# A change to a kernel

A Trainium2 kernel in Tile for eight cores. Each change is traced through the code before it is run; then its result is given, and at the end why.

## The inputs

From the reference program:

~~~python
D_MODEL = 1024
BATCH = 1
SEQ = 1024
DEPTH = 1
HEAD_DIM = 64
BLK = 128
A_GROUPS = ((128, 1), (512, 4), (2048, 16))
A_HEADS = 4
B_Q_HEADS = 8
B_KV_HEADS = 2
B_WINDOW = 128
C_HEADS = 4
N_BRANCH = 3
NUM_BUCKETS = 32
MAX_DISTANCE = max(w for w, _ in A_GROUPS)
D_FF = 4 * D_MODEL
CONV_WIDTH = 3
EPS = 1e-6
A_WIDTH = A_HEADS * HEAD_DIM
B_WIDTH = B_Q_HEADS * HEAD_DIM
C_WIDTH = C_HEADS * HEAD_DIM
B_GROUP = B_Q_HEADS // B_KV_HEADS
N_A_GROUP_HEADS = len(A_GROUPS) * A_HEADS
N_BIAS_HEADS = N_A_GROUP_HEADS + B_Q_HEADS
A_QKV_COLS = 3 * N_A_GROUP_HEADS * HEAD_DIM
B_Q_COLS = B_WIDTH
B_KV_COLS = 2 * B_KV_HEADS * HEAD_DIM
C_QKV_COLS = 3 * C_WIDTH
GATE_COLS = N_BRANCH * D_MODEL
OFF_B_Q = A_QKV_COLS
OFF_B_KV = OFF_B_Q + B_Q_COLS
OFF_C = OFF_B_KV + B_KV_COLS
OFF_GATE = OFF_C + C_QKV_COLS
IN_COLS = OFF_GATE + GATE_COLS
SCALE = HEAD_DIM ** -0.5
kernel_name = 'hybrid_dilated_swa_stickbreak_convffn'
_drawn_inputs = setup_float32
def setup_float32(seed: int = 0) -> dict:
    key = jax.random.key(0)
    ks = jax.random.split(key, 17)
    def nrm(k, shape, scale):
        return jax.random.normal(k, shape, jnp.float32) * scale
    def gain(k):
        return 1.0 + nrm(k, (DEPTH, D_MODEL), 0.1)
    return {
        'x': nrm(ks[0], (BATCH, SEQ, D_MODEL), 1.0),
        'rel_bias': nrm(ks[1], (NUM_BUCKETS, N_BIAS_HEADS), 0.5),
        'attn_pre_norm': gain(ks[2]),
        'w_in': nrm(ks[3], (DEPTH, D_MODEL, IN_COLS), D_MODEL ** -0.5),
        'b_gate': nrm(ks[4], (DEPTH, N_BRANCH, D_MODEL), 0.1),
        'sinks': nrm(ks[5], (DEPTH, B_Q_HEADS), 0.5),
        'w_br_a': nrm(ks[6], (DEPTH, A_WIDTH, D_MODEL), A_WIDTH ** -0.5),
        'w_br_b': nrm(ks[7], (DEPTH, B_WIDTH, D_MODEL), B_WIDTH ** -0.5),
        'w_br_c': nrm(ks[8], (DEPTH, C_WIDTH, D_MODEL), C_WIDTH ** -0.5),
        'w_out': nrm(ks[9], (DEPTH, D_MODEL, D_MODEL), D_MODEL ** -0.5),
        'attn_post_norm': gain(ks[10]),
        'ffn_pre_norm': gain(ks[11]),
        'w_up': nrm(ks[12], (DEPTH, D_MODEL, 2 * D_FF), D_MODEL ** -0.5),
        'conv_w': nrm(ks[13], (DEPTH, CONV_WIDTH, 2 * D_FF), CONV_WIDTH ** -0.5),
        'conv_b': nrm(ks[14], (DEPTH, 2 * D_FF), 0.02),
        'w_down': nrm(ks[15], (DEPTH, D_FF, D_MODEL), D_FF ** -0.5),
        'ffn_post_norm': gain(ks[16]),
    }
def setup_float32(seed=0):
    import zlib
    import numpy as np
    out = dict(_drawn_inputs(seed))
    spreads = {}
    factors = {'sinks': 8.0, 'conv_b': 3.48}
    for name, (base, spread) in spreads.items():
        noise = np.random.default_rng([zlib.crc32(name.encode()), seed]).standard_normal(out[name].shape)
        drawn = base * np.exp(spread * noise) if base else spread * noise
        out[name] = __import__('jax').numpy.asarray(drawn.astype(out[name].dtype))
    for name, factor in factors.items():
        out[name] = (out[name] * factor).astype(out[name].dtype)
    return out
def setup_inputs():
    return {k: jnp.asarray(v).astype(jnp.bfloat16) for k, v in setup_float32(0).items()}
~~~

## The kernel

This version passes the check below.

~~~python
import numpy as np
import ml_dtypes
from concourse import mybir
import concourse.bass as bass
BF = mybir.dt.bfloat16
F32 = mybir.dt.float32
AF = mybir.ActivationFunctionType
OP = mybir.AluOpType
AX = mybir.AxisListType
GROUPS = [list(range(8))]
NEG = -1e30
EPS = 1e-6
def input_shard_spec():
    return {}
def _bucket(dist):
    nf = np.maximum(dist, 1).astype(np.float32)
    ratio = np.log(nf / np.float32(16)) / np.float32(np.log(2048 / 16)) * np.float32(16)
    large = np.minimum(16 + ratio.astype(np.int32), 31)
    return np.where(dist < 16, dist, large)
def _segment(dists, ok, mult=1):
    n = len(dists)
    m = np.zeros((33, n), np.float32)
    b = _bucket(np.maximum(dists * mult, 0))
    for i in range(n):
        m[b[i] if ok[i] else 32, i] = 1.0
    return m
def _onehots():
    y = np.arange(320)
    ev, od = 2 * (191 - y), 2 * (192 - y) - 1
    win = lambda d, hi: (d >= 0) & (d <= hi)
    segs = [_segment(ev, win(ev, 128)), _segment(od, win(od, 128))]
    z = np.arange(383)
    d1 = 255 - z
    segs.append(_segment(d1, win(d1, 128), 4))
    z = np.arange(255)
    d2 = 127 - z
    segs.append(_segment(d2 // 2, (d2 >= 0) & (d2 % 2 == 0), 16))
    z = np.arange(192)
    e, o = 2 * (127 - z), 2 * (128 - z) - 1
    segs += [_segment(e, win(e, 127)), _segment(o, win(o, 127))]
    offs = np.cumsum([0] + [s.shape[1] for s in segs])
    return np.concatenate(segs, 1), [int(v) for v in offs]
def kernel(tc, ins, outs):
    nc = tc.nc
    P = 128
    bf = ml_dtypes.bfloat16
    onehot, seg = _onehots()
    nx = onehot.shape[1]
    tau = np.concatenate([2 * np.arange(64), 2 * np.arange(64) + 1])
    ident = np.eye(P)
    anti = np.eye(P)[::-1]
    tri = -(tau[:, None] >= tau[None, :]).astype(np.float32)
    cm = np.zeros((2, P, 64), np.float32)
    for par in range(2):
        cm[par] = tau[:, None] < (2 * np.arange(64) + par)[None, :]
    fold = np.tile(np.eye(64), (2, 2))
    consts = np.concatenate([ident, anti, tri, -np.ones((P, P)), fold], 1).astype(bf)
    c_dram = nc.inline_tensor(consts, name="kc_mats")
    oh_dram = nc.inline_tensor(onehot.astype(bf), name="kc_onehot")
    cm_dram = nc.inline_tensor(cm.astype(bf), name="kc_cmask")
    bias_dram = nc.dram_tensor("bias_vecs", [4, nx], BF)
    spid = nc.sync.partition_id()
    sh, sp_ = spid // 2, spid % 2
    gpid = nc.gpsimd.partition_id()
    gh, gp = gpid // 2, gpid % 2
    x = ins["x"][0]
    w_in = ins["w_in"][0].rearrange("(k p) c -> p k c", p=P)
    keep = tc.alloc_tile_pool(name="keep", bufs=1)
    cmat = keep.tile([P, 5 * P], BF, name="cmat")
    xall = keep.tile([P, 8, 1024], BF, name="xall", tag="big")
    wout = keep.tile([P, 8, 1024], BF, name="wout")
    wup = keep.tile([P, 8, 2, 512], BF, name="wup")
    wdown = keep.tile([P, 4, 1024], BF, name="wdown")
    gpost = keep.tile([P, 1024], BF, name="gpost")
    gffn = keep.tile([P, 1024], BF, name="gffn")
    gfin = keep.tile([P, 512], BF, name="gfin")
    xown = keep.tile([P, 1024], BF, name="xown")
    small = keep.tile([P, 35], F32, name="small")
    convwf = small[:, 0:24].rearrange("p (j g f) -> p j g f", j=3, g=2)
    convbf = small[:, 24:32].rearrange("p (g f) -> p g f", g=2)
    got_o = keep.tile([P, 8, 128], BF, name="got_o")
    got_g = keep.tile([P, 8, 3, 128], BF, name="got_g")
    mhalf = keep.tile([P, 1], F32, name="mhalf")
    IDENT, ANTI, TRI, NONES = (cmat[:, i * P:(i + 1) * P] for i in range(4))
    fold = keep.tile([P, P], F32, name="fold")
    front = tc.alloc_tile_pool(name="front", bufs=1)
    watt = front.tile([P, 8, 15, 64], BF, name="watt")
    wgate = front.tile([P, 8, 3, 128], BF, name="wgate")
    hT = front.tile([P, 8, 1024], BF, name="hT")
    hTo = front.tile([P, 8, 512], BF, name="hTo")
    gpre = front.tile([P, 1024], BF, name="gpre")
    oh_sb = front.tile([33, nx], BF, name="oh_sb")
    tbl = front.tile([33, 4], BF, name="tbl")
    cmask = front.tile([P, 64], BF, name="cmask")
    nsink = front.tile([P, 1], F32, name="nsink")
    crow = front.tile([35, P], BF, name="crow")
    relb = front.tile([32, 20], BF, name="relb")
    sink8 = front.tile([P, 8], BF, name="sink8")
    cm2 = front.tile([P, 2, 64], BF, name="cm2")
    bgh = front.tile([P, 3], F32, name="bgh")
    xv = x.rearrange("(n i two) d -> n two i d", n=8, two=2)
    def load_x(i):
        nc.sync.dma_start(out=xall[:, i, :], in_=xv[i])
    def load_cols(dsts, base, step, mult):
        for g, dst in enumerate(dsts):
            nc.sync.dma_start(out=watt[:, :, dst, :],
                              in_=w_in[:, :, bass.ds(base + g * step + mult * 64, 64)])
    warm = front.tile([P, 1], F32, name="warm")
    nc.vector.memset(warm[:], 0.0)
    nc.scalar.activation(warm[:], warm[:], AF.Square)
    nc.scalar.dma_start(out=gpre[:], in_=ins["attn_pre_norm"][0:1, :].to_broadcast([P, 1024]))
    nc.scalar.dma_start(out=cmat[:], in_=c_dram[:, :])
    nc.scalar.dma_start(out=relb[:], in_=ins["rel_bias"][:, :])
    nc.gpsimd.dma_start(out=oh_sb[:], in_=oh_dram[:, :])
    nc.gpsimd.dma_start(out=cm2[:], in_=cm_dram[:, :, :].rearrange("o p c -> p o c"))
    nc.gpsimd.dma_start(out=sink8[:], in_=ins["sinks"][0:1, :].to_broadcast([P, 8]))
    OC = 2304 + 512 + 256
    for i in range(4):
        load_x(i)
    load_cols((6,), 768, 256, sh)
    load_cols((7,), OC + 256, 256, sh)
    for i in range(4, 8):
        load_x(i)
    load_cols((3, ), OC, 256, sh)
    load_cols((2,), 512, 256, sh)
    load_cols((8,), 2304, 64, spid)
    load_cols((9,), 2304 + 512, 64, spid // 4)
    load_cols((10,), 1536, 256, sh)
    load_cols((11,), 2304 + 512 + 128, 64, spid // 4)
    load_cols((12,), OC + 512, 256, sh)
    def late_loads():
        load_cols((0, 1), 0, 256, sh)
        load_cols((4, 5), 1024, 256, sh)
        load_cols((13, 14), 1792, 256, sh)
        nc.sync.dma_start(out=crow[32:35, :], in_=ins["b_gate"][0, :, bass.ds(spid * 128, 128)])
        for br in range(3):
            nc.sync.dma_start(out=wgate[:, :, br, :],
                              in_=w_in[:, :, bass.ds(3840 + (0, 2, 1)[br] * 1024 + spid * 128, 128)])
        for gv in range(2):
            for j in range(3):
                nc.sync.dma_start(out=crow[8 * j + 4 * gv:8 * j + 4 * gv + 4, :], in_=ins["conv_w"][0, j, bass.ds(gv * 4096 + spid * 512, 512)].rearrange("(f p) -> f p", p=P))
            nc.sync.dma_start(out=crow[24 + 4 * gv:28 + 4 * gv, :], in_=ins["conv_b"][0, bass.ds(gv * 4096 + spid * 512, 512)].rearrange("(f p) -> f p", p=P))
    for m in range(3):
        nc.gpsimd.tensor_copy(tbl[0:32, m:m + 1], relb[:, bass.ds(gh + 4 * m, 1)])
    nc.gpsimd.tensor_copy(tbl[0:32, 3:4], relb[:, bass.ds(gpid + 12, 1)])
    nc.vector.memset(tbl[32:33, :], NEG)
    nc.vector.memset(mhalf[:], -0.5)
    pspool = tc.alloc_tile_pool(name="ps", bufs=1, space=bass.MemoryType.PSUM)
    def ps_tr():
        return pspool.tile([P, 1024], BF, name="ps_tr", tag="tr", bufs=2)
    def ps_mm():
        return pspool.tile([P, 512], F32, name="ps_mm", tag="mm", bufs=2)
    def ps_g():
        return pspool.tile([P, 512], F32, name="ps_g", tag="g", bufs=1)
    def ps_s():
        return pspool.tile([P, 512], F32, name="ps_s", tag="s", bufs=2)
    def ps_o():
        return pspool.tile([65, 512], F32, name="ps_o", tag="o", bufs=1)
    bv = front.tile([4, nx], BF, name="bv")
    for c0 in range(0, nx, 512):
        n = min(512, nx - c0)
        pb = ps_s()
        nc.tensor.matmul(pb[0:4, 0:n], lhsT=tbl[0:33, :], rhs=oh_sb[0:33, c0:c0 + n], start=True, stop=True)
        nc.vector.tensor_copy(bv[:, c0:c0 + n], pb[0:4, 0:n])
    nc.sync.dma_start(out=bias_dram[:, :], in_=bv[:])
    h0 = front.tile([P, 3, 2, 64], BF, name="h0")
    h1 = front.tile([P, 256], BF, name="h1")
    h2 = front.tile([P, 128], BF, name="h2")
    hB = front.tile([P, 2, 2, 64], BF, name="hB")
    def hankel(row, off, np_, dims):
        base = bias_dram[row:row + 1, :]
        return bass.AP(tensor=base.tensor, offset=row * nx + off, ap=[[1, np_]] + dims)
    def hankel_dyn(row, off_expr, np_, dims, lim):
        v = bias_dram[row:row + 1, bass.ds(off_expr, lim)]
        return bass.AP(tensor=v.tensor, offset=v.offset, ap=[[1, np_]] + dims)
    nc.sync.dma_start(out=h0[:, :, 0, :], in_=hankel_dyn(0, sp_ * 320, P, [[64, 3], [1, 64]], 319))
    nc.sync.dma_start(out=h0[:, :, 1, :], in_=hankel_dyn(0, 321 - sp_ * 321, P, [[64, 3], [1, 64]], 319))
    nc.sync.dma_start(out=h1[:], in_=hankel(1, seg[2], P, [[1, 256]]))
    nc.sync.dma_start(out=h2[:], in_=hankel(2, seg[3], P, [[1, 128]]))
    sE, sO = seg[4], seg[5]
    nc.sync.dma_start(out=hB[0:64, :, 0, :], in_=hankel(3, sO, 64, [[64, 2], [1, 64]]))
    nc.sync.dma_start(out=hB[0:64, :, 1, :], in_=hankel(3, sE, 64, [[64, 2], [1, 64]]))
    nc.sync.dma_start(out=hB[64:128, :, 0, :], in_=hankel(3, sE, 64, [[64, 2], [1, 64]]))
    nc.sync.dma_start(out=hB[64:128, :, 1, :], in_=hankel(3, sO + 1, 64, [[64, 2], [1, 64]]))
    late_loads()
    def rstd_of(ssq, out):
        nc.vector.tensor_scalar(ssq, ssq, EPS, None, OP.add)
        nc.gpsimd.tensor_tensor(out, ssq, mhalf[:], OP.pow)
    xns = {}
    def norm(i):
        ssq = front.tile([P, 1], F32, name="ssq", tag="ssq", bufs=4)
        rs = front.tile([P, 1], F32, name="rs", tag="rs", bufs=4)
        jk = front.tile([P, 1024], BF, name="junk", tag="junk", bufs=1)
        nc.scalar.activation(jk[:], xall[:, i, :], AF.Square, scale=1.0 / 32, accum_out=ssq[:])
        rstd_of(ssq[:], rs[:])
        xn = front.tile([P, 1024], BF, name="xn", tag="xn", bufs=4)
        nc.vector.tensor_tensor(xn[:], xall[:, i, :], gpre[:], OP.mult)
        nc.vector.tensor_scalar(xn[:], xn[:], rs[:], None, OP.mult)
        xns[i] = xn
    def tposed(i):
        xn = xns.pop(i)
        pt = ps_tr()
        for k in range(8):
            nc.tensor.transpose(pt[:, k * P:(k + 1) * P], xn[:, k * P:(k + 1) * P], IDENT)
        src = pt[:].rearrange("p (k t) -> p k t", k=8)
        (nc.scalar.copy if i % 2 else nc.vector.tensor_copy)(hT[:, :, i * P:(i + 1) * P], src)
        nc.gpsimd.tensor_copy(hTo[:, :, i * 64:(i + 1) * 64], hT[:, :, bass.ds(gp * 64 + i * 128, 64)])
    def norm_tiles(a, b):
        for i in range(a, b):
            norm(i)
            if i > a:
                tposed(i - 1)
        tposed(b - 1)
    qT = {n: front.tile([64, 512], BF, name="qT" + n) for n in ("0", "1", "2", "C")}
    kT = {n: front.tile([64, 512], BF, name="kT" + n) for n in ("1", "2")}
    kTf = {n: front.tile([64, 1024], BF, name="kTf" + n) for n in ("0", "B", "C")}
    qTB = front.tile([64, 1024], BF, name="qTB")
    def wpair(k, a):
        return watt[:, k, a:a + 2, :].rearrange("p a c -> p (a c)")
    def proj_pair(a, own, half, outa, outb, sa=1.0, sb=1.0):
        pm = ps_mm()
        for k in range(8):
            rhs = hTo[:, k, :] if own else hT[:, k, half * 512:(half + 1) * 512]
            nc.tensor.matmul(pm[:], lhsT=wpair(k, a), rhs=rhs, start=(k == 0), stop=(k == 7))
        nc.scalar.activation(outa, pm[0:64, :], AF.Copy, scale=sa)
        if sb == 1.0:
            nc.vector.tensor_copy(outb, pm[64:128, :])
        else:
            nc.vector.tensor_scalar(outb, pm[64:128, :], sb, None, OP.mult)
    hs = lambda t, h: t[:, h * 512:(h + 1) * 512]
    vall = front.tile([P, 8, 3, 65], BF, name="vall")
    v1 = front.tile([P, 4, 65], BF, name="v1")
    v2 = front.tile([P, 4, 65], BF, name="v2")
    def vtile(i):
        pm = ps_g() if i % 2 else ps_mm()
        for k in range(8):
            nc.tensor.matmul(pm[:, 0:192], lhsT=hT[:, k, i * P:(i + 1) * P], rhs=watt[:, k, 10:13, :], start=(k == 0), stop=(k == 7))
        nc.vector.tensor_copy(vall[:, i, :, 0:64], pm[:, 0:192].rearrange("p (a c) -> p a c", a=3))
    send_o = front.tile([P, 8, 128], BF, name="send_o")
    send_g = front.tile([P, 8, 3, 128], BF, name="send_g")
    def slots(a):
        return a.rearrange("p (t s) (h two i) -> p h two t s i", s=2, h=2, two=2)
    def blocks(a):
        return a.rearrange("p (t two s i) -> p two t s i", two=2, s=2, i=32)
    def gates():
        for br in range(3):
            for h in range(2):
                pm = ps_g()
                for k in range(8):
                    nc.tensor.matmul(pm[:], lhsT=wgate[:, k, br, :], rhs=hT[:, k, h * 512:(h + 1) * 512], start=(k == 0), stop=(k == 7))
                    yield
                th = front.tile([P, 512], F32, name="th", tag="th", bufs=2)
                nc.scalar.activation(th[:], pm[:], AF.Tanh, bias=bgh[:, br:br + 1], scale=0.5)
                for par in range(2):
                    nc.gpsimd.tensor_scalar(slots(send_g[:, :, br, :])[:, h, par], blocks(th[:])[:, par], 0.5, 0.5, OP.mult, OP.add)
    gate_steps = gates()
    def pull(n):
        for _ in range(n):
            next(gate_steps, None)
    norm_tiles(0, 4)
    proj_pair(6, False, 0, hs(kTf["0"], 0), hs(kTf["C"], 0))
    proj_pair(8, False, 0, hs(qTB, 0), hs(kTf["B"], 0), 0.125, 1.0)
    norm_tiles(4, 8)
    nc.gpsimd.tensor_copy(cmask[:], cm2[:, bass.ds(gp, 1), :].rearrange("p o c -> p (o c)"))
    nc.gpsimd.tensor_scalar(nsink[:], sink8[:, bass.ds(gpid, 1)], -1.0, None, OP.mult)
    for t in (vall, v1, v2):
        nc.gpsimd.memset(t[:], 1.0)
    proj_pair(6, False, 1, hs(kTf["0"], 1), hs(kTf["C"], 1))
    proj_pair(2, True, 0, qT["2"][:], qT["C"][:], 0.125, 0.125)
    zoff = [0]
    for j in range(8):
        zoff.append(zoff[-1] + 512 - 64 * j)
    hi = front.tile([P, zoff[8]], BF, name="hi")
    lo = front.tile([P, zoff[8]], BF, name="lo")
    for j in range(8):
        n = 512 - 64 * j
        z = ps_mm()
        nc.tensor.matmul(z[:, 0:n], lhsT=kTf["C"][:, j * P:(j + 1) * P], rhs=qT["C"][:, 64 * j:512], start=True, stop=True)
        s = slice(zoff[j], zoff[j] + n)
        spf = front.tile([P, 512], F32, name="spf", tag="spf", bufs=2)
        nc.scalar.activation(spf[:, 0:n], z[:, 0:n], AF.Softplus)
        nc.vector.tensor_tensor(spf[:, 0:64], spf[:, 0:64], cmask[:], OP.mult)
        nc.vector.tensor_copy(hi[:, s], spf[:, 0:n])
        nc.gpsimd.tensor_tensor(lo[:, s], spf[:, 0:n], hi[:, s], OP.subtract)
    proj_pair(0, True, 0, qT["0"][:], qT["1"][:], 0.125, 0.125)
    proj_pair(4, True, 0, kT["1"][:], kT["2"][:])
    proj_pair(8, False, 1, hs(qTB, 1), hs(kTf["B"], 1), 0.125, 1.0)
    for i in range(8):
        vtile(i)
    pc = ps_tr()
    nc.tensor.transpose(pc[:, 0:35], crow[:], IDENT[0:35, 0:35])
    nc.vector.tensor_copy(small[:], pc[:, 0:35])
    for br in range(3):
        o = 32 + (0, 2, 1)[br]
        nc.vector.tensor_scalar(bgh[:, br:br + 1], small[:, o:o + 1], 0.5, None, OP.mult)
    pm = ps_mm()
    hTov = lambda k: hTo[:, k, :]
    for r in range(2):
        for b in range(2):
            u = r * 2 + b
            for k in range(8):
                nc.tensor.matmul(pm[:, u * 64:(u + 1) * 64], lhsT=hTo[:, k, 256 * b + r:256 * b + r + 255:2], rhs=watt[:, k, 13, :], start=(k == 0), stop=(k == 7))
    for u in range(4):
        for k in range(8):
            lhs = hTo[:, k, u:u + 509:4]
            nc.tensor.matmul(pm[:, 256 + u * 64:256 + (u + 1) * 64], lhsT=lhs, rhs=watt[:, k, 14, :], start=(k == 0), stop=(k == 7))
    nc.vector.tensor_copy(v1[:, :, 0:64], pm[:, 0:256].rearrange("p (a c) -> p a c", a=4))
    nc.vector.tensor_copy(v2[:, :, 0:64], pm[:, 256:512].rearrange("p (a c) -> p a c", a=4))
    wbr = keep.tile([P, 8, 1024], BF, name="wbr", tag="big")
    for t in (wbr[0:1, 0, 0:1], wout[0:1, 0, 0:1], wup[0:1, 0, 0, 0:1], wdown[0:1, 0, 0:1], gpost[0:1, 0:1], gffn[0:1, 0:1], gfin[0:1, 0:1], xown[0:1, 0:1]):
        nc.gpsimd.tensor_copy(t, wgate[0:1, 0, 2, 0:1])
    wb = {n: ins["w_br_" + n][0] for n in "abc"}
    nc.sync.dma_start(out=wbr[0:64, 0:4, :], in_=wb["a"].rearrange("(h q) d -> q h d", q=64))
    nc.sync.dma_start(out=wbr[0:64, 4:8, :], in_=wb["c"].rearrange("(h q) d -> q h d", q=64))
    nc.sync.dma_start(out=wbr[64:128, :, :], in_=wb["b"].rearrange("(h q) d -> q h d", q=64))
    nc.sync.dma_start(out=wout[:], in_=ins["w_out"][0].rearrange("(k p) d -> p k d", p=P))
    for t, n in ((gpost, "attn_post_norm"), (gffn, "ffn_pre_norm")):
        nc.sync.dma_start(out=t[:], in_=ins[n][0:1, :].to_broadcast([P, 1024]))
    for h in range(2):
        nc.sync.dma_start(out=xown[h * 64:(h + 1) * 64, :], in_=x[bass.ds(spid * 64 + h * 512, 64), :])
        nc.sync.dma_start(out=gfin[h * 64:(h + 1) * 64, :], in_=ins["ffn_post_norm"][0:1, h * 512:(h + 1) * 512].to_broadcast([64, 512]))
    wu = ins["w_up"][0].rearrange("(k p) c -> p k c", p=P)
    for gv in range(2):
        nc.sync.dma_start(out=wup[:, :, gv, :], in_=wu[:, :, bass.ds(gv * 4096 + spid * 512, 512)])
    nc.sync.dma_start(out=wdown[:], in_=ins["w_down"][0, bass.ds(spid * 512, 512), :].rearrange("(f p) d -> p f d", p=P))
    negm = front.tile([P, 12], BF, name="negm")
    pA = {}
    q1v = lambda t, r, b: t[:, 256 * b + r:256 * b + r + 255:2]
    q2v = lambda t, u: t[:, u:u + 509:4]
    for j in range(4):
        lo_t = max(2 * j - 1, 0)
        nk = (2 * j + 2 - lo_t) * P
        ps = ps_s()
        nc.tensor.matmul(ps[:, 0:nk], lhsT=qT["0"][:, j * P:(j + 1) * P], rhs=kTf["0"][:, lo_t * P:lo_t * P + nk], start=True, stop=False)
        nc.tensor.matmul(ps[:, 0:nk], lhsT=ANTI, rhs=h0[:].rearrange("p a b c -> p (a b c)")[:, 384 - nk:384], start=False, stop=True)
        pull(3)
        nc.vector.tensor_reduce(negm[:, j:j + 1], ps[:, 0:nk], AX.X, OP.max, negate=True)
        pa = front.tile([P, 384], BF, name="pA0", tag="pA0", bufs=4)
        nc.scalar.activation(pa[:, 0:nk], ps[:, 0:nk], AF.Exp, bias=negm[:, j:j + 1])
        pA[j] = (pa, nk, [(vall[:, lo_t + c, 0, :]) for c in range(nk // P)])
    for r in range(2):
        for b in range(2):
            blk = 4 + 2 * r + b
            nk = P * (b + 1)
            ps = ps_s()
            for c in range(b + 1):
                nc.tensor.matmul(ps[:, c * P:(c + 1) * P], lhsT=q1v(qT["1"], r, b), rhs=q1v(kT["1"], r, c), start=True, stop=False)
                nc.tensor.matmul(ps[:, c * P:(c + 1) * P], lhsT=ANTI, rhs=h1[:, 256 - nk + c * P:256 - nk + (c + 1) * P], start=False, stop=True)
            pull(3)
            nc.vector.tensor_reduce(negm[:, blk:blk + 1], ps[:, 0:nk], AX.X, OP.max, negate=True)
            pa = front.tile([P, 256], BF, name="pA1", tag="pA1", bufs=4)
            nc.scalar.activation(pa[:, 0:nk], ps[:, 0:nk], AF.Exp, bias=negm[:, blk:blk + 1])
            pA[blk] = (pa, nk, [v1[:, 2 * r + c, :] for c in range(b + 1)])
    for u in range(4):
        blk = 8 + u
        ps = ps_s()
        nc.tensor.matmul(ps[:, 0:P], lhsT=q2v(qT["2"], u), rhs=q2v(kT["2"], u), start=True, stop=False)
        nc.tensor.matmul(ps[:, 0:P], lhsT=ANTI, rhs=h2[:], start=False, stop=True)
        pull(3)
        nc.vector.tensor_reduce(negm[:, blk:blk + 1], ps[:, 0:P], AX.X, OP.max, negate=True)
        pa = front.tile([P, 128], BF, name="pA2", tag="pA2", bufs=4)
        nc.scalar.activation(pa[:], ps[:, 0:P], AF.Exp, bias=negm[:, blk:blk + 1])
        pA[blk] = (pa, P, [v2[:, u, :]])
    def acols(t, blk):
        if blk < 4:
            return t[:, blk * P:(blk + 1) * P]
        if blk < 8:
            r, b = divmod(blk - 4, 2)
            return t[:, 256 * b + r:256 * b + r + 255:2]
        u = blk - 8
        return t[:, u:u + 509:4]
    negB = front.tile([P, 8], F32, name="negB")
    lB = front.tile([P, 8], F32, name="lB")
    eB = front.tile([P, 8], F32, name="eB")
    pB = front.tile([P, 8, 256], BF, name="pB")
    hBf = hB[:].rearrange("p a b c -> p (a b c)")
    for i in range(0, 8, 2):
        ps = ps_s()
        for o in range(2):
            t = i + o
            lo_t = max(t - 1, 0)
            nk = (t + 1 - lo_t) * P
            dst = ps[:, o * 256 + 256 - nk:o * 256 + 256]
            nc.tensor.matmul(dst, lhsT=qTB[:, t * P:(t + 1) * P], rhs=kTf["B"][:, lo_t * P:lo_t * P + nk], start=True, stop=False)
            nc.tensor.matmul(dst, lhsT=ANTI, rhs=hBf[:, 256 - nk:256], start=False, stop=True)
        pull(3)
        if i == 0:
            nc.vector.tensor_reduce(negB[:, 0:1], ps[:, 128:256], AX.X, OP.max, negate=True)
            nc.vector.tensor_reduce(negB[:, 1:2], ps[:, 256:512], AX.X, OP.max, negate=True)
        else:
            nc.vector.tensor_reduce(negB[:, i:i + 2], ps[:].rearrange("p (a c) -> p a c", a=2), AX.X, OP.max, negate=True)
        nc.vector.tensor_scalar(negB[:, i:i + 2], negB[:, i:i + 2], nsink[:], None, OP.min)
        for o in range(2):
            t = i + o
            c0 = 128 if t == 0 else 0
            nc.scalar.activation(pB[:, t, c0:256], ps[:, o * 256 + c0:o * 256 + 256], AF.Exp, bias=negB[:, t:t + 1], accum_out=lB[:, t:t + 1])
    sinkf = front.tile([P, 1], F32, name="sinkf")
    nc.vector.tensor_scalar(sinkf[:], nsink[:], -1.0, None, OP.mult)
    nc.scalar.activation(eB[:], negB[:], AF.Exp, bias=sinkf[:])
    nc.vector.tensor_tensor(lB[:], lB[:], eB[:], OP.add)
    nc.vector.reciprocal(lB[:], lB[:])
    pull(100)
    with tc.collective(replica_groups=GROUPS, shared_outs=[got_g[:]], sems=1, stream="gates") as cc:
        i1 = cc.remote_dma_broadcast_einops(got_g[:].rearrange("p r b t -> p r (b t)"), send_g[:].rearrange("p s b t -> p s (b t)"), remote_sem=cc.sems[0], rearrange="R p S c -> S p R c")
        cc.wait_inc(cc.sems[0], i1, acquire=[got_g[:]])
    mrow = front.tile([1, 512], BF, name="mrow")
    for g in range(3):
        pr = ps_mm()
        for blk in range(4 * g, 4 * g + 4):
            nc.tensor.matmul(acols(pr[0:1, :], blk), lhsT=negm[:, blk:blk + 1], rhs=IDENT, start=True, stop=True)
        if g == 0:
            nc.vector.tensor_copy(mrow[:], pr[0:1, :])
        else:
            nc.vector.tensor_tensor(mrow[:], pr[0:1, :], mrow[:], OP.min)
    ones = front.tile([1, 64], F32, name="ones")
    oneb = front.tile([1, 1], BF, name="oneb")
    nc.vector.memset(ones[:], 1.0)
    nc.vector.memset(oneb[:], 1.0)
    pb = ps_mm()
    for blk in range(12):
        nc.tensor.matmul(pb[:, blk:blk + 1], lhsT=acols(mrow[0:1, :], blk), rhs=oneb[0:1, 0:1], start=True, stop=True)
    cA = front.tile([P, 12], F32, name="cA")
    nc.vector.tensor_tensor(cA[:], pb[:, 0:12], negm[:], OP.subtract)
    nc.scalar.activation(cA[:], cA[:], AF.Exp)
    oA = ps_o()
    ptile, nslot = None, 0
    todo = []
    def flush():
        nonlocal ptile, todo
        if not todo:
            return
        pts = front.tile([P, 1024], BF, name="pts", tag="pts", bufs=2)
        n = len(todo) * P
        if flush.alt:
            nc.scalar.copy(pts[:, 0:n], ptile[:, 0:n])
        else:
            nc.vector.tensor_copy(pts[:, 0:n], ptile[:, 0:n])
        flush.alt = not flush.alt
        for s, fn in enumerate(todo):
            fn(pts[:, s * P:(s + 1) * P])
        ptile, todo = None, []
    flush.alt = False
    def push(src, fn):
        nonlocal ptile
        if ptile is None:
            ptile = ps_tr()
        s = len(todo)
        nc.tensor.transpose(ptile[:, s * P:(s + 1) * P], src, IDENT)
        todo.append(fn)
        if len(todo) == 8:
            flush()
    for blk in range(12):
        pa, nk, vs = pA[blk]
        nc.vector.tensor_scalar(pa[:, 0:nk], pa[:, 0:nk], cA[:, blk:blk + 1], None, OP.mult)
        for c, v in enumerate(vs):
            def fn(pt, blk=blk, c=c, v=v, last=(c == len(vs) - 1)):
                nc.tensor.matmul(acols(oA[:, :], blk), lhsT=v, rhs=pt, start=(blk == 0 and c == 0), stop=(blk == 11 and last), skip_group_check=True)
            push(pa[:, c * P:(c + 1) * P], fn)
    flush()
    rl = front.tile([1, 512], F32, name="rl")
    nc.vector.reciprocal(rl[:], oA[64:65, :])
    pbc = ps_mm()
    nc.tensor.matmul(pbc[0:64, :], lhsT=ones[:], rhs=rl[:], start=True, stop=True)
    bcs = front.tile([64, 512], F32, name="bcs")
    nc.scalar.copy(bcs[:], pbc[0:64, :])
    nc.vector.tensor_tensor(send_o[0:64, :, 0:64].rearrange("p s (h i) -> p h s i", h=2), oA[0:64, :].rearrange("p (h s i) -> p h s i", h=2, s=8), bcs[:].rearrange("p (h s i) -> p h s i", h=2, s=8), OP.mult)
    for half in range(2):
        oB = ps_o()
        for t in range(4 * half, 4 * half + 4):
            c0 = 128 if t == 0 else 0
            nc.vector.tensor_scalar(pB[:, t, c0:256], pB[:, t, c0:256], lB[:, t:t + 1], None, OP.mult)
            cs = [1] if t == 0 else [0, 1]
            for c in cs:
                def fn(pt, t=t, c=c, first=(c == cs[0]), oB=oB):
                    q = (t % 4) * P
                    nc.tensor.matmul(oB[0:64, q:q + P], lhsT=vall[:, t - 1 + c, 1, 0:64], rhs=pt, start=first, stop=(c == 1))
                push(pB[:, t, c * P:(c + 1) * P], fn)
        flush()
        for par in range(2):
            (nc.vector.tensor_copy, nc.scalar.copy)[par](slots(send_o[64:128, :, :])[:, half, par], blocks(oB[0:64, :])[:, par])
    oC = ps_s()[0:65, :]
    for j in range(8):
        n = 512 - 64 * j
        z = ps_mm()
        s = slice(zoff[j], zoff[j] + n)
        nc.tensor.matmul(z[:, 0:n], lhsT=kTf["C"][:, j * P:(j + 1) * P], rhs=qT["C"][:, 64 * j:512], start=True, stop=False)
        nc.tensor.matmul(z[:, 0:n], lhsT=TRI, rhs=hi[:, s], start=False, stop=False)
        nc.tensor.matmul(z[:, 0:n], lhsT=TRI, rhs=lo[:, s], start=False, stop=(j == 7))
        for jj in range(j + 1, 8):
            nn = 512 - 64 * jj
            nc.tensor.matmul(z[:, n - nn:n], lhsT=NONES, rhs=hi[:, zoff[jj]:zoff[jj] + nn], start=False, stop=(jj == 7))
        wt = front.tile([P, 512], BF, name="wt", tag="wt", bufs=2)
        nc.scalar.activation(wt[:, 0:n], z[:, 0:n], AF.Exp)
        nc.vector.tensor_tensor(wt[:, 0:64], wt[:, 0:64], cmask[:], OP.mult)
        nc.tensor.matmul(oC[0:64, 64 * j:512], lhsT=vall[:, j, 2, 0:64], rhs=wt[:, 0:n], start=(j == 0), stop=(j == 7))
    nc.scalar.copy(send_o[0:64, :, 64:128].rearrange("p s (h i) -> p h s i", h=2), oC[0:64, :].rearrange("p (h s i) -> p h s i", h=2, s=8))
    with tc.collective(replica_groups=GROUPS, shared_outs=[got_o[:]], sems=1) as cc:
        i2 = cc.remote_dma_broadcast_einops(got_o[:], send_o[:], remote_sem=cc.sems[0], rearrange="R p S c -> S p R c")
        cc.wait_inc(cc.sems[0], i2, acquire=[got_o[:]])
    pspool.release()
    front.release()
    back = tc.alloc_tile_pool(name="back", bufs=1, reuse_waits="tile")
    ps2 = tc.alloc_tile_pool(name="ps2", bufs=1, space=bass.MemoryType.PSUM, reuse_waits="tile")
    NP = 4
    KP = 8 // NP
    hfa = [back.tile([P, 8, KP, 128], BF, name=f"hfa{q}") for q in range(NP)]
    pay = [back.tile([P, KP, 128], BF, name=f"pay{q}") for q in range(NP)]
    x2 = back.tile([P, 1024], F32, name="x2")
    nc.vector.tensor_copy(fold[:], cmat[:, 4 * P:5 * P])
    mT = back.tile([P, 8, 128], BF, name="mT")
    tg = back.tile([P, 8, 3, 128], BF, name="tg")
    ph = ps2.tile([P, 1024], F32, name="ph", tag="h", bufs=1)
    for kk in range(4):
        pac = ps2.tile([P, 2, 2, 128], F32, name="pac", tag="m", bufs=2)
        pbb = ps2.tile([P, 2, 128], F32, name="pbb", tag="mb", bufs=2)
        for o in range(2):
            kc = slice((2 * kk + o) * P, (2 * kk + o + 1) * P)
            for r in range(8):
                br, h = divmod(r, 4)
                rhs = got_o[0:64, 2 * h:2 * h + 2, br * 64:br * 64 + 64].rearrange("p r (h i) -> p h r i", h=2)
                nc.tensor.matmul(pac[:, o, br, :], lhsT=wbr[0:64, r, kc], rhs=rhs, start=(h == 0), stop=(h == 3))
                nc.tensor.matmul(pbb[:, o, :], lhsT=wbr[64:128, r, kc], rhs=got_o[64:128, r, :], start=(r == 0), stop=(r == 7))
        ks = slice(2 * kk, 2 * kk + 2)
        nc.vector.tensor_tensor(tg[:, ks, 0:2, :], pac[:], got_g[:, ks, 0:2, :], OP.mult)
        nc.vector.tensor_tensor(tg[:, ks, 2, :], pbb[:], got_g[:, ks, 2, :], OP.mult)
        ms = back.tile([P, 2, 128], BF, name="ms", tag="msum", bufs=2)
        nc.gpsimd.tensor_tensor(ms[:], tg[:, ks, 0, :], tg[:, ks, 1, :], OP.add)
        for o in range(2):
            nat = mT[:, 2 * kk + o, :].rearrange("p (h i two) -> p h two i", h=2, two=2)
            two = lambda a: a.rearrange("p (h two i) -> p h two i", h=2, two=2)
            nc.vector.tensor_tensor(nat, two(ms[:, o, :]), two(tg[:, 2 * kk + o, 2, :]), OP.add)
    for k in range(8):
        for dh in range(2):
            nc.tensor.matmul(ph[:, dh * 512:(dh + 1) * 512], lhsT=mT[:, k, :], rhs=wout[:, k, dh * 512:(dh + 1) * 512], start=(k == 0), stop=(k == 7))
    def rstd2(ssq, out):
        e = back.tile([P, 1], F32, name="msq", tag="msq", bufs=2)
        nc.vector.tensor_scalar(e[:], ssq, EPS, None, OP.add)
        nc.gpsimd.tensor_tensor(out, e[:], mhalf[:], OP.pow)
    jk2 = back.tile([P, 1024], BF, name="jk2")
    st = back.tile([P, 8], F32, name="st")
    hg = back.tile([P, 1024], F32, name="hg")
    nc.scalar.activation(jk2[:], ph[:], AF.Square, scale=1.0 / 32, accum_out=st[:, 0:1])
    nc.vector.tensor_tensor(hg[:], ph[:], gpost[:], OP.mult)
    rstd2(st[:, 0:1], st[:, 1:2])
    nc.vector.scalar_tensor_tensor(x2[:], hg[:], st[:, 1:2], xown[:], OP.mult, OP.add)
    nc.scalar.activation(jk2[:], x2[:], AF.Square, scale=1.0 / 32, accum_out=st[:, 2:3])
    nc.vector.tensor_tensor(hg[:], x2[:], gffn[:], OP.mult)
    rstd2(st[:, 2:3], st[:, 3:4])
    hf = back.tile([P, 1024], BF, name="hf")
    pt = ps2.tile([P, 1024], BF, name="pt2", tag="pt2", bufs=1)
    with tc.collective(replica_groups=GROUPS, shared_outs=[t[:] for t in hfa], sems=NP) as cc:
        for q in range(NP):
            cs = slice(q * KP * P, (q + 1) * KP * P)
            nc.vector.tensor_scalar(hf[:, cs], hg[:, cs], st[:, 3:4], None, OP.mult)
            for k in range(q * KP, (q + 1) * KP):
                nc.tensor.transpose(pt[:, k * P:(k + 1) * P], hf[:, k * P:(k + 1) * P], IDENT)
            (nc.scalar.copy if q % 2 == 0 else nc.vector.tensor_copy)(pay[q][:], pt[:, cs].rearrange("p (k t) -> p k t", k=KP))
            inc = cc.remote_dma_broadcast_einops(hfa[q][:].rearrange("p r k t -> p r (k t)"), pay[q][:].rearrange("p k t -> p (k t)"), remote_sem=cc.sems[q], repeat="R p c -> S p R c")
        for q in range(NP):
            cc.wait_inc(cc.sems[q], inc, acquire=[hfa[q][:]])
    x2h = [back.tile([P, 512], F32, name=f"x2h{h}") for h in range(2)]
    for h in range(2):
        for dh in range(2):
            nc.scalar.copy(x2h[h][dh * 64:(dh + 1) * 64, :], x2[h * 64:(h + 1) * 64, dh * 512:(dh + 1) * 512])
    ps2.release()
    ps3 = tc.alloc_tile_pool(name="ps3", bufs=1, space=bass.MemoryType.PSUM, reuse_waits="tile")
    act = [back.tile([P, 4, 512], BF, name=f"act{h}") for h in range(2)]
    prev = back.tile([P, 8, 2], F32, name="prev")
    for h in range(2):
        for f in range(4):
            acc = {}
            for gv in range(2):
                pu = ps3.tile([P, 512], F32, name="pu", tag="u", bufs=6)
                for k in range(8):
                    nc.tensor.matmul(pu[:], lhsT=wup[:, k, gv, f * P:(f + 1) * P], rhs=hfa[k // KP][:, :, k % KP, h * 64:(h + 1) * 64], start=(k == 0), stop=(k == 7))
                a = back.tile([P, 512], F32, name="acc", tag="acc", bufs=4)
                w = [convwf[:, j, gv, f:f + 1] for j in range(3)]
                nc.scalar.activation(a[:], pu[:], AF.Identity, bias=convbf[:, gv, f:f + 1], scale=w[2])
                nc.vector.scalar_tensor_tensor(a[:, 1:512], pu[:, 0:511], w[1], a[:, 1:512], OP.mult, OP.add)
                nc.vector.scalar_tensor_tensor(a[:, 2:512], pu[:, 0:510], w[0], a[:, 2:512], OP.mult, OP.add)
                pv = prev[:, 2 * f + gv, :]
                if h == 0:
                    nc.scalar.copy(pv, pu[:, 510:512])
                else:
                    nc.vector.scalar_tensor_tensor(a[:, 0:1], pv[:, 1:2], w[1], a[:, 0:1], OP.mult, OP.add)
                    nc.vector.scalar_tensor_tensor(a[:, 0:2], pv, w[0], a[:, 0:2], OP.mult, OP.add)
                acc[gv] = a
            ge = back.tile([P, 512], BF, name="ge", tag="ge", bufs=2)
            nc.scalar.activation(ge[:], acc[0][:], AF.Gelu_apprx_tanh)
            nc.vector.tensor_tensor(act[h][:, f, :], ge[:], acc[1][:], OP.mult)
    ov = outs[0][0].rearrange("(h r i) d -> h i r d", h=2, i=64)
    tick = [0]
    NC = (1, 2)
    yp = [[back.tile([P, 8, 512 // NC[h]], BF, name=f"yp{h}{c}") for c in range(NC[h])] for h in range(2)]
    yg = [[back.tile([P, 8, 512 // NC[h]], BF, name=f"yg{h}{c}") for c in range(NC[h])] for h in range(2)]
    def down(h, c):
        cw = 512 // NC[h]
        for t in range(4):
            for dh in range(2):
                py = ps3.tile([P, 512], F32, name="py", tag="u", bufs=6)
                d0 = dh * 512 + c * cw
                for f in range(4):
                    nc.tensor.matmul(py[:, 0:cw], lhsT=act[h][:, f, t * P:(t + 1) * P], rhs=wdown[:, f, d0:d0 + cw], start=(f == 0), stop=(f == 3))
                for o in range(2):
                    (nc.vector.tensor_copy if tick[0] % 2 else nc.scalar.copy)(yp[h][c][dh * 64:(dh + 1) * 64, 2 * t + o, :], py[o * 64:(o + 1) * 64, 0:cw])
                tick[0] += 1
    with tc.collective(replica_groups=GROUPS, shared_outs=[t[:] for g in yg for t in g], sems=3) as cc:
        pend = []
        for h in range(2):
            for c in range(NC[h]):
                down(h, c)
                inc = cc.remote_dma_broadcast_einops(yg[h][c][:], yp[h][c][:], remote_sem=cc.sems[len(pend)], rearrange="R p S c -> S p R c")
                pend.append((len(pend), inc, yg[h][c]))
        for k, inc, t in pend:
            cc.wait_inc(cc.sems[k], inc, acquire=[t[:]])
    def last(h):
        cw = 512 // NC[h]
        pf = ps3.tile([P, 512], F32, name="pf", tag="f", bufs=1)
        for c, g in enumerate(yg[h]):
            for r in range(8):
                nc.tensor.matmul(pf[:, c * cw:(c + 1) * cw], lhsT=IDENT, rhs=g[:, r, :], start=(r == 0), stop=(r == 7))
        sq = back.tile([P, 2], F32, name="sq", tag="sq", bufs=2)
        nc.scalar.activation(jk2[:, 0:512], pf[:], AF.Square, scale=1.0 / 32, accum_out=sq[:, 0:1])
        pq = ps3.tile([P, 1], F32, name="pq", tag="q", bufs=1)
        nc.tensor.matmul(pq[:], lhsT=fold[:], rhs=sq[:, 0:1], start=True, stop=True)
        rstd2(pq[:], sq[:, 1:2])
        fo = back.tile([P, 512], F32, name="fo", tag="fo", bufs=2)
        fin = back.tile([P, 512], BF, name=f"fin{h}")
        nc.vector.tensor_tensor(fo[:], pf[:], gfin[:], OP.mult)
        nc.vector.scalar_tensor_tensor(fin[:], fo[:], sq[:, 1:2], x2h[h][:], OP.mult, OP.add)
        return fin
    fall = [back.tile([P, 8, 512], BF, name=f"fall{h}") for h in range(2)]
    with tc.collective(replica_groups=GROUPS, shared_outs=[t[:] for t in fall], sems=2, stream="out") as cc:
        incs = []
        for h in range(2):
            fin = last(h)
            incs.append(cc.remote_dma_broadcast_einops(fall[h][:], fin[:], remote_sem=cc.sems[h], repeat="R p c -> S p R c"))
        for h in range(2):
            cc.wait_inc(cc.sems[h], incs[h], acquire=[fall[h][:]])
    for h in range(2):
        for dh in range(2):
            (nc.sync, nc.scalar)[dh].dma_start(out=ov[h][:, :, dh * 512:(dh + 1) * 512], in_=fall[h][dh * 64:(dh + 1) * 64, :, :])
    ps3.release()
    back.release()
    keep.release()
~~~

## The check

Each version is built for the chip and then run in the instruction-level simulator with its race detector on. The run must end, and the outputs must be finite and agree with the reference within bounds. A version can fail by a data race, a semaphore race, a deadlock, NaN or inf, wrong values, a read of memory that it has not written, or a refusal by the build. The simulator fills memory that was never written with NaN and refuses most reads of bytes that still belong to an earlier tile. Tile gives a tile its slot at its first write; tiles of one tag take their slots in the order in which the code first writes them, while other ready work may be reordered; a deadlock over slots is found when the kernel is built.

## Change 1, to the kernel above

~~~diff
--- before.py
+++ after.py
@@ -128,10 +128,10 @@
     load_cols((10,), 1536, 256, sh)
     load_cols((11,), 2304 + 512 + 128, 64, spid // 4)
     load_cols((12,), OC + 512, 256, sh)
+    load_cols((0, 1), 0, 256, sh)
+    load_cols((4, 5), 1024, 256, sh)
+    load_cols((13, 14), 1792, 256, sh)
     def late_loads():
-        load_cols((0, 1), 0, 256, sh)
-        load_cols((4, 5), 1024, 256, sh)
-        load_cols((13, 14), 1792, 256, sh)
         nc.sync.dma_start(out=crow[32:35, :], in_=ins["b_gate"][0, :, bass.ds(spid * 128, 128)])
         for br in range(3):
             nc.sync.dma_start(out=wgate[:, :, br, :],
@@ -478,10 +478,10 @@
         flush()
         for par in range(2):
             (nc.vector.tensor_copy, nc.scalar.copy)[par](slots(send_o[64:128, :, :])[:, half, par], blocks(oB[0:64, :])[:, par])
-    oC = ps_s()[0:65, :]
+    oC = ps_g()[0:65, :]
     for j in range(8):
         n = 512 - 64 * j
-        z = ps_mm()
+        z = ps_s()
         s = slice(zoff[j], zoff[j] + n)
         nc.tensor.matmul(z[:, 0:n], lhsT=kTf["C"][:, j * P:(j + 1) * P], rhs=qT["C"][:, 64 * j:512], start=True, stop=False)
         nc.tensor.matmul(z[:, 0:n], lhsT=TRI, rhs=hi[:, s], start=False, stop=False)
@@ -500,6 +500,10 @@
     pspool.release()
     front.release()
     back = tc.alloc_tile_pool(name="back", bufs=1, reuse_waits="tile")
+    epsc = back.tile([P, 1], F32, name="epsc")
+    dum = back.tile([P, 4], F32, name="dum")
+    nc.vector.memset(epsc[:], EPS)
+    nc.scalar.activation(dum[:, 0:1], send_o[:, 0, 0:1], AF.Sqrt, scale=0.0, bias=epsc[:])
     ps2 = tc.alloc_tile_pool(name="ps2", bufs=1, space=bass.MemoryType.PSUM, reuse_waits="tile")
     NP = 4
     KP = 8 // NP
@@ -509,7 +513,12 @@
     nc.vector.tensor_copy(fold[:], cmat[:, 4 * P:5 * P])
     mT = back.tile([P, 8, 128], BF, name="mT")
     tg = back.tile([P, 8, 3, 128], BF, name="tg")
-    ph = ps2.tile([P, 1024], F32, name="ph", tag="h", bufs=1)
+    def finish_merge(kk, ms):
+        for o in range(2):
+            nat = mT[:, 2 * kk + o, :].rearrange("p (h i two) -> p h two i", h=2, two=2)
+            two = lambda a: a.rearrange("p (h two i) -> p h two i", h=2, two=2)
+            nc.vector.tensor_tensor(nat, two(ms[:, o, :]), two(tg[:, 2 * kk + o, 2, :]), OP.add)
+    late = None
     for kk in range(4):
         pac = ps2.tile([P, 2, 2, 128], F32, name="pac", tag="m", bufs=2)
         pbb = ps2.tile([P, 2, 128], F32, name="pbb", tag="mb", bufs=2)
@@ -524,40 +533,50 @@
         nc.vector.tensor_tensor(tg[:, ks, 0:2, :], pac[:], got_g[:, ks, 0:2, :], OP.mult)
         nc.vector.tensor_tensor(tg[:, ks, 2, :], pbb[:], got_g[:, ks, 2, :], OP.mult)
         ms = back.tile([P, 2, 128], BF, name="ms", tag="msum", bufs=2)
-        nc.gpsimd.tensor_tensor(ms[:], tg[:, ks, 0, :], tg[:, ks, 1, :], OP.add)
-        for o in range(2):
-            nat = mT[:, 2 * kk + o, :].rearrange("p (h i two) -> p h two i", h=2, two=2)
-            two = lambda a: a.rearrange("p (h two i) -> p h two i", h=2, two=2)
-            nc.vector.tensor_tensor(nat, two(ms[:, o, :]), two(tg[:, 2 * kk + o, 2, :]), OP.add)
+        (nc.vector if kk == 3 else nc.gpsimd).tensor_tensor(ms[:], tg[:, ks, 0, :], tg[:, ks, 1, :], OP.add)
+        if late:
+            finish_merge(*late)
+        late = (kk, ms)
+    finish_merge(*late)
+    ph = [ps2.tile([P, 512], F32, name=f"ph{d}", tag=f"h{d}", bufs=1) for d in range(2)]
     for k in range(8):
         for dh in range(2):
-            nc.tensor.matmul(ph[:, dh * 512:(dh + 1) * 512], lhsT=mT[:, k, :], rhs=wout[:, k, dh * 512:(dh + 1) * 512], start=(k == 0), stop=(k == 7))
-    def rstd2(ssq, out):
-        e = back.tile([P, 1], F32, name="msq", tag="msq", bufs=2)
-        nc.vector.tensor_scalar(e[:], ssq, EPS, None, OP.add)
-        nc.gpsimd.tensor_tensor(out, e[:], mhalf[:], OP.pow)
+            nc.tensor.matmul(ph[dh][:], lhsT=mT[:, k, :], rhs=wout[:, k, dh * 512:(dh + 1) * 512], start=(k == 0), stop=(k == 7))
     jk2 = back.tile([P, 1024], BF, name="jk2")
-    st = back.tile([P, 8], F32, name="st")
+    st = back.tile([P, 12], F32, name="st")
     hg = back.tile([P, 1024], F32, name="hg")
-    nc.scalar.activation(jk2[:], ph[:], AF.Square, scale=1.0 / 32, accum_out=st[:, 0:1])
-    nc.vector.tensor_tensor(hg[:], ph[:], gpost[:], OP.mult)
-    rstd2(st[:, 0:1], st[:, 1:2])
-    nc.vector.scalar_tensor_tensor(x2[:], hg[:], st[:, 1:2], xown[:], OP.mult, OP.add)
-    nc.scalar.activation(jk2[:], x2[:], AF.Square, scale=1.0 / 32, accum_out=st[:, 2:3])
-    nc.vector.tensor_tensor(hg[:], x2[:], gffn[:], OP.mult)
-    rstd2(st[:, 2:3], st[:, 3:4])
+    def rstd2(parts, c):
+        src = parts[0]
+        if len(parts) == 2:
+            nc.scalar.activation(st[:, c:c + 1], parts[0], AF.Identity, bias=parts[1])
+            src = st[:, c:c + 1]
+        nc.scalar.activation(st[:, c + 1:c + 2], src, AF.Sqrt, bias=epsc[:])
+        nc.vector.reciprocal(st[:, c + 1:c + 2], st[:, c + 1:c + 2])
+        return st[:, c + 1:c + 2]
+    H = [slice(0, 512), slice(512, 1024)]
+    for d in (0, 1):
+        nc.scalar.activation(jk2[:, H[d]], ph[d][:], AF.Square, scale=1.0 / 32, accum_out=st[:, d:d + 1])
+        nc.vector.tensor_tensor(hg[:, H[1 - d]], ph[1 - d][:], gpost[:, H[1 - d]], OP.mult)
+    rs = rstd2([st[:, 0:1], st[:, 1:2]], 2)
+    for d in (0, 1):
+        nc.vector.scalar_tensor_tensor(x2[:, H[d]], hg[:, H[d]], rs, xown[:, H[d]], OP.mult, OP.add)
+        nc.scalar.activation(jk2[:, H[d]], x2[:, H[d]], AF.Square, scale=1.0 / 32, accum_out=st[:, 4 + d:5 + d])
+    for d in (0, 1):
+        nc.vector.tensor_tensor(hg[:, H[d]], x2[:, H[d]], gffn[:, H[d]], OP.mult)
+    rs = rstd2([st[:, 4:5], st[:, 5:6]], 6)
     hf = back.tile([P, 1024], BF, name="hf")
     pt = ps2.tile([P, 1024], BF, name="pt2", tag="pt2", bufs=1)
     with tc.collective(replica_groups=GROUPS, shared_outs=[t[:] for t in hfa], sems=NP) as cc:
         for q in range(NP):
             cs = slice(q * KP * P, (q + 1) * KP * P)
-            nc.vector.tensor_scalar(hf[:, cs], hg[:, cs], st[:, 3:4], None, OP.mult)
+            nc.vector.tensor_scalar(hf[:, cs], hg[:, cs], rs, None, OP.mult)
             for k in range(q * KP, (q + 1) * KP):
                 nc.tensor.transpose(pt[:, k * P:(k + 1) * P], hf[:, k * P:(k + 1) * P], IDENT)
             (nc.scalar.copy if q % 2 == 0 else nc.vector.tensor_copy)(pay[q][:], pt[:, cs].rearrange("p (k t) -> p k t", k=KP))
             inc = cc.remote_dma_broadcast_einops(hfa[q][:].rearrange("p r k t -> p r (k t)"), pay[q][:].rearrange("p k t -> p (k t)"), remote_sem=cc.sems[q], repeat="R p c -> S p R c")
         for q in range(NP):
             cc.wait_inc(cc.sems[q], inc, acquire=[hfa[q][:]])
+    nc.scalar.activation(dum[:, 1:2], rs, AF.Gelu_apprx_tanh)
     x2h = [back.tile([P, 512], F32, name=f"x2h{h}") for h in range(2)]
     for h in range(2):
         for dh in range(2):
@@ -588,6 +607,7 @@
             ge = back.tile([P, 512], BF, name="ge", tag="ge", bufs=2)
             nc.scalar.activation(ge[:], acc[0][:], AF.Gelu_apprx_tanh)
             nc.vector.tensor_tensor(act[h][:, f, :], ge[:], acc[1][:], OP.mult)
+    nc.scalar.activation(dum[:, 2:3], act[1][:, 3, 0:1], AF.Sqrt, scale=0.0, bias=epsc[:])
     ov = outs[0][0].rearrange("(h r i) d -> h i r d", h=2, i=64)
     tick = [0]
     NC = (1, 2)
@@ -623,7 +643,8 @@
         nc.scalar.activation(jk2[:, 0:512], pf[:], AF.Square, scale=1.0 / 32, accum_out=sq[:, 0:1])
         pq = ps3.tile([P, 1], F32, name="pq", tag="q", bufs=1)
         nc.tensor.matmul(pq[:], lhsT=fold[:], rhs=sq[:, 0:1], start=True, stop=True)
-        rstd2(pq[:], sq[:, 1:2])
+        nc.scalar.activation(sq[:, 1:2], pq[:], AF.Sqrt, bias=epsc[:])
+        nc.vector.reciprocal(sq[:, 1:2], sq[:, 1:2])
         fo = back.tile([P, 512], F32, name="fo", tag="fo", bufs=2)
         fin = back.tile([P, 512], BF, name=f"fin{h}")
         nc.vector.tensor_tensor(fo[:], pf[:], gfin[:], OP.mult)
~~~

### Trace

1. The diff in order.
 - Three `load_cols` calls (watt slots 0,1,4,5,13,14) leave `late_loads` and run earlier on the sync queue.
 - `oC` moves from tag s to tag g; `z` in the C loop moves from tag mm to tag s.
 - After `front.release()`: new tiles `epsc` [P,1] and `dum` [P,4], a memset, and a Sqrt activation reading `send_o`.
 - The merge add is delayed one trip through `late`; the kk=3 add goes to the vector engine.
 - `ph` becomes two one-bank tiles, tags h0 and h1.
 - `rstd2` becomes Sqrt plus reciprocal in `st` [P,12]; the work is cut in halves `H`.
 - Two more `dum` activations (Gelu, Sqrt), and the last norm uses Sqrt and reciprocal on `pq`.

2. Loads. The calls pass the same dst, base, step and mult. Slots 0,1 read column 0+g*256+sh*64; 13,14 read 1792+g*256+sh*64. `watt` is never rewritten, so an earlier load only takes queue time ahead of the `bias_dram` store. First reads are `proj_pair(0, ...)`, `proj_pair(4, ...)` and the v1/v2 matmuls, all after the loads in the code. Closed by the per-tile dependency on `watt`.

3. Does `oC` in tag g wedge? The tag has one slot. Earlier users are odd `vtile` trips and six gate tiles; `pull(100)` exhausts the generator before this point, and each gate tile ends with its Tanh. No `ps_g()` follows `oC`, so its slot is taken once and held until the copy to `send_o`. `z` in tag s: two slots, the last earlier holders are score tiles whose last read is an Exp. Trip j=0 takes one slot, j=1 the other, j=2 waits for the Exp of j=0, which waits on nothing later. j=7 likewise. Shapes are all [P,512] F32, one bank. The j=0 matmul into `oC` covers columns 0:512 with start set, and j=7 covers 448:512 with stop. No slot cycle here.

4. `send_o[:, 0, 0:1]` after `front.release()`. Who writes those bytes? Partitions 0:64 come from the `oA` product (slot 0, column 0), partitions 64:128 from the `oB` copies. Both precede the read, so the value is finite; scale 0.0 times it plus 1e-6 gives a valid Sqrt argument. The question is whether later bytes land there first. Front tiles before `send_o` add up, padded, to about 76.3 KB (watt 15360, wgate 6144, hT 16384, hTo 8192, gpre 2048, constants and bias tables near 9.6 KB, q/k tiles 14.3 KB, v tiles 4.2 KB). If tiles are laid out in code order, `back` reaches that offset only in `yp`: hfa 16384, pay 2048, x2 4096, mT 2048, tg 6144, and so on to about 79 KB before `yg`. `yp` is filled long after; the dummy read sits on the ACT queue ahead of those copies that fill `yp` through `nc.scalar.copy`; the others are on the vector engine. ACT is strict FIFO by the Trainium skill's TensorE page, though FIFO alone is not completion order.

5. Does this read form a cycle? `dum` and `epsc` are the first 64 padded bytes of `back`, over `watt`, whose last users are projection and V matmuls. The pool is `reuse_waits="tile"`, so the write of `dum` waits on the overlaid tile, not on `send_o`. Releases depend on all accessors of a tile, so if this read is counted, the release of `send_o` waits for it and nothing the read needs waits for that release. Whether the builder accepts an access traced after the pool's release is not decided by the printed lines. This is left as the main risk.

6. Merge pipeline. Tag msum has two slots. kk=0: ms0 written, no finish. kk=1: ms1 written, then finish(0) reads ms0. kk=2: ms2 takes ms0's slot, whose reader finish(0) is already issued. kk=3: ms3 takes ms1's slot after finish(1) from the kk=2 trip, then finish(2); after the loop finish(3). `mT` chunks 0..7 are all written before the `wout` matmuls. ms3 on the vector engine has SBUF operands, legal. Suspicion of a missed chunk ends at the final `finish_merge(*late)`.

7. PSUM count in `ps2`: pac 512 fp32 is one bank times 2, pbb padded one times 2, h0 and h1 one each, pt2 1024 bf16 one bank: 7 of 8. Each `ph[d]` has one accumulation group with start at k=0 and stop at k=7, in its own bank, so alternating dh clears nothing of the other.

8. Norm arithmetic. Loop d=0: Square on ph[0] into st0, vector writes hg 512:1024 from ph[1]; d=1 does the opposite halves. All of hg is written. `rstd2(..., 2)`: st2 = st0 + st1 by Identity with a [P,1] bias; st3 = sqrt(st2 + eps), reciprocal in place. Scale 1/32 squared is 1/1024, so the two halves sum to the mean of squares. Second call: st4, st5, then st6 and st7. No column is reused while wanted, and st7 is `rs` for `hf`. hg is rewritten after x2 read it, an access Tile orders. The Trainium skill advises exactly reciprocal plus a Sqrt ACTIVATE for Rsqrt; its Sqrt error, tens of ULP measured, is far below bf16 rounding.

9. Last norm: ACT reads `pq` from PSUM with bias `epsc`, which lives in `back` until its release. `sq[:, 1:2]` is written by Sqrt before reciprocal and the final multiply. The old path changed `pq` in place; nothing else reads it.

10. Other dummies: `dum` column 1 reads `rs`, column 2 reads `act[1][:, 3, 0:1]`, both written before. `dum` is never read, so its unwritten column 3 is harmless. Names `late`, `H`, `rs` clash with no later use. Added bytes are small: two tiny tiles and a few columns.

11. Weighing: slots, banks, sums and columns all close. The riskiest new access is the read of `send_o` after its pool's release; release depending on all accessors, with per-tile reuse waits, is what closes it, since the overlay at that offset is late. A refusal of that access remains possible. The forecast is a pass with moderate confidence.

Verdict before the run: it passes the check (chance of passing: 66 in 100).

### Result

The version deadlocked.

~~~text
concourse.bass_interp.DeadlockException: Deadlock detected!
Tile pac_1268 (needed by I-1270, InstMatmult from kernel.py::530) is waiting for a slot of tag 'm' of pool 'ps2' (bufs=2); all of that tag's slots are held by pac_1190, pac_1228.
Tile pbb_1269 (needed by I-1271, InstMatmult from kernel.py::531) is waiting for a slot of tag 'mb' of pool 'ps2' (bufs=2); all of that tag's slots are held by pbb_1191, pbb_1229.
If the tiles on a line above must be live at the same time, raise bufs= for their tag or give some of them another tag.
Core 0, ins I-1167, BassTilePoolBoundary (release boundary of pool front) from kernel.py::501 deadlocked waiting for instruction I-1174, InstActivation from kernel.py::506 to complete in instruction I-1167
Core 0, ins I-1167, BassTilePoolBoundary (release boundary of pool front) from kernel.py::501 deadlocked waiting for instruction I-1981, BassTileRelease from test.py::544 to start in instruction I-1167
Core 0, ins I-1168, BassTilePoolBoundary (alloc boundary of pool back) from kernel.py::502 deadlocked waiting for instruction I-1167, BassTilePoolBoundary (release boundary of pool front) from kernel.py::501 to start in instruction I-1168
Core 0, ins I-1173, InstMemset from kernel.py::505 deadlocked waiting for instruction I-1168, BassTilePoolBoundary (alloc boundary of pool back) from kernel.py::502 to complete in instruction I-1173
Core 0, ins I-1174, InstActivation from kernel.py::506 deadlocked waiting for instruction I-1168, BassTilePoolBoundary (alloc boundary of pool back) from kernel.py::502 to complete in instruction I-1174
Core 0, ins I-1174, InstActivation from kernel.py::506 deadlocked waiting for instruction I-1173, InstMemset from kernel.py::505 to complete in instruction I-1174
Core 0, ins I-1224, InstTensorTensor from kernel.py::533 deadlocked waiting for instruction I-1168, BassTilePoolBoundary (alloc boundary of pool back) from kernel.py::502 to complete in instruction I-1224
[cut]
~~~

## Trying a fix

I-1174 at kernel.py::506 is the added Sqrt activation. It reads `send_o[:, 0, 0:1]`, a tile of `front`, and writes `dum`, a tile of `back`. Its write waits for I-1168, the alloc boundary of `back`, which waits for I-1167, the release boundary of `front`. Because of the read, I-1167 waits for I-1174: a cycle. I-1981, on which I-1167 also waits, is likely the release of `send_o`. I-1173, the memset of `epsc`, and the multiply I-1224 only queue behind I-1168; with no gate multiply run, pac_1190, pac_1228, pbb_1191 and pbb_1229 hold both slots of `m` and `mb`, so more bufs would not help. With `dum` in `back`, the read must name no `front` tile. With scale 0.0 its value is unused, so `epsc` serves and keeps the early Sqrt after the boundary. The other two dummies read `back` tiles.

~~~diff
--- before.py
+++ after.py
@@ -504,5 +504,5 @@
     dum = back.tile([P, 4], F32, name="dum")
     nc.vector.memset(epsc[:], EPS)
-    nc.scalar.activation(dum[:, 0:1], send_o[:, 0, 0:1], AF.Sqrt, scale=0.0, bias=epsc[:])
+    nc.scalar.activation(dum[:, 0:1], epsc[:], AF.Sqrt, scale=0.0, bias=epsc[:])
     ps2 = tc.alloc_tile_pool(name="ps2", bufs=1, space=bass.MemoryType.PSUM, reuse_waits="tile")
     NP = 4
~~~

The activation then touches only `epsc` and `dum`, both in `back`, so the boundary of `front` no longer waits for anything behind itself. The last access of `send_o` is again the push to `got_o`, before the release. No tile, slot or byte is added; PSUM stays at 7 banks in `ps2` and 8 in `ps3`. The deadlock may have hidden a fault in the halved norms or the moved C loop, but their slots and columns recount cleanly. Chance of passing: 88 in 100.

The patched version passed the check.

The pass confirms that the read of `send_o` closed the cycle and that no second fault was hidden in the halved norms or the moved C loop; the patched version was not run on a chip. The patch cures the fault. It gives up only the direct data dependence on `send_o`: the activation now follows the memset of `epsc`, still behind the boundary of `front`. No other place needs mending.

## Why change 1 failed

The deciding rule is that the release boundary of a pool waits for every accessor of its tiles, while an instruction that writes a tile of the pool allocated after it on its bytes waits for that boundary. The message shows both waits; the code shows one instruction on both sides. `reuse_waits="tile"` did not lift the second wait. In the kernel before the change no instruction after `front.release()` touched a `front` tile.

On a chip. The build stops while the instructions are being ordered, so no program exists and nothing reaches a chip.

The trace in hindsight. Step 5 went wrong. It stated that the release of `send_o` waits for the read and that "nothing the read needs waits for that release". The second half was assumed: the read is one instruction with the write of `dum[:, 0:1]`, and `dum` is in `back`. `reuse_waits="tile"` was taken to mean that this write waits only on the overlaid `watt`.

The printed order of `front.release()`, `back = tc.alloc_tile_pool(...)` and the activation showed that the instruction stands on both sides of the boundary. Step 5 left open whether the build accepts such an access, which the printed code alone does not settle. Step 11 then called it closed while still allowing for a refusal.

Step 4 spent its effort on whether later bytes overlay `send_o`, which could not matter before the boundary was passed. Steps 3, 6 and 7 named no other fault, and the pass of the patched version bears out their slot and bank counts. Step 8's "exactly" is too strong: the advice it cites takes the reciprocal first and then the Sqrt, while the code takes the Sqrt first; this has no part in the failure. Step 9 is wrong that the old path changed `pq` in place: the removed `rstd2` wrote `ssq` plus EPS into its own tile `e` and only read `pq`. This too has no part in the failure.

To carry over. When a change adds an instruction after a pool's release, check which pool each of its operands belongs to: one that reads or writes a tile of the released pool and also reads or writes a tile of the pool allocated after it on its bytes stands on both sides of the boundary, because the release waits for it and it waits, directly or through the writer of the tile it reads, for the allocation behind that release.
